# A change to a kernel

A Trainium2 kernel in raw Bass. Each change is traced through the code before it is run; then its result is given, and at the end why.

## The inputs

From the reference program:

~~~python
D_MODEL = 1024
BATCH = 1
SEQ = 256
DEPTH = 1
HEAD_DIM = 64
MIX_WIDTH = D_MODEL
ATTN_HEADS = 6
ATTN_KV_HEADS = 2
ATTN_GROUP = ATTN_HEADS // ATTN_KV_HEADS
ATTN_WIDTH = ATTN_HEADS * HEAD_DIM
ATTN_KV_WIDTH = ATTN_KV_HEADS * HEAD_DIM
WINDOW = 128
BLOCK_Q = 128
N_BUCKETS = 32
MAX_EXACT = N_BUCKETS // 2
MAX_DISTANCE = WINDOW
RWKV_HEADS = 6
RWKV_HEAD_DIM = 64
RWKV_WIDTH = RWKV_HEADS * RWKV_HEAD_DIM
D_DECAY_LORA = 32
D_AAA_LORA = 32
D_MV_LORA = 16
D_GATE_LORA = 64
RWKV_SHIFT_COLS = 3 * RWKV_WIDTH + D_DECAY_LORA + D_AAA_LORA + D_GATE_LORA
MEM_TOKENS = 256
MEM_HEADS = 4
MEM_WIDTH = MIX_WIDTH - ATTN_WIDTH - RWKV_WIDTH
IN_BASE = ATTN_WIDTH + 2 * ATTN_KV_WIDTH + RWKV_SHIFT_COLS + MEM_WIDTH
D_FF = 2816
CONV_WIDTH = 3
EPS = 1e-6
GN_EPS = 64e-5
L2_EPS = 1e-12
MOBA_HEADS = 8
MOBA_HEAD_DIM = 64
MOBA_BLOCK = 256
MOBA_TOPK = 3
MOBA_Q_CHUNK = 64
DIFF_HEADS = 4
DIFF_HEAD_DIM = 64
ATTN_Q_BLOCK = 128
ROPE_THETA = 10000.0
N_GROUPS = 4
EXPERT_TOPK = 2
def setup_inputs(seed=0):
    out = dict(first_inputs(seed))
    for name, value in second_inputs(seed + 1).items():
        if name != "x":
            out[name + "_2"] = value
    return out
def setup_inputs(seed=0):
    import zlib
    import numpy as np
    out = dict(_drawn_inputs(seed))
    spreads = {}
    factors = {'attn_q_norm': 3.748,
     'attn_k_norm': 3.945,
     'attn_sinks': 8.0,
     'rwkv_w2': 2.744,
     'rwkv_k_k': 3.917,
     'rwkv_ln_b': 7.286,
     'mem_norm_g': 5.857,
     'mem_q_norm': 8.0,
     'mem_k_norm': 8.0,
     'conv_b': 3.394,
     'b_ada_2': 3.362,
     'norm1_g_2': 8.0,
     'lambda_q1_2': 8.0,
     'lambda_k1_2': 8.0,
     'lambda_q2_2': 3.106,
     'lambda_k2_2': 7.409,
     'diff_subln_g_2': 8.0,
     'norm2_g_2': 7.447,
     'b_group_2': 8.0,
     'b_expert_2': 22.271,
     'final_g_2': 8.266}
    for name, (base, spread) in spreads.items():
        noise = np.random.default_rng([zlib.crc32(name.encode()), seed]).standard_normal(out[name].shape)
        drawn = base * np.exp(spread * noise) if base else spread * noise
        out[name] = jnp.asarray(drawn.astype(out[name].dtype))
    for name, factor in factors.items():
        out[name] = (out[name] * factor).astype(out[name].dtype)
    return out
~~~

## The kernel

This version passes the check below. Parts that the changes do not touch are left out, as marked.

~~~python
import math
import numpy as np
import concourse.bass as bass
from concourse import mybir
T = 256
D = 1024
NEG = -1.0e30
LAM0 = 0.8 - 0.6 * math.exp(-0.3 * 0)
NSLOT = 32
NE = 32
def const_layout():
    names = [("ident", 128), ("ones", 128), ("perm", 128), ("cos", 256), ("sin", 256),
# ... lines 13 to 78 left out
END = object()
# ... lines 80 to 102 left out
        self.eng, self.seen = eng, {}
    def wait_ge(self, sem, value):
        if self.seen.get(id(sem), 0) < value:
            self.eng.wait_ge(sem, value)
            self.seen[id(sem)] = value
def block_kernel(nc, A, out):
    from contextlib import ExitStack
    F = mybir.dt.float32
# ... lines 111 to 115 left out
    MUL, ADD, SUB, MAX, MIN, EQ = ALU.mult, ALU.add, ALU.subtract, ALU.max, ALU.min, ALU.is_equal
# ... lines 117 to 120 left out
    with ctx:
        s = {n: ctx.enter_context(nc.semaphore("s_" + n)) for n in SEMS}
        def sb(name, off, n, dt=F):
            if off + n > 53208:
                raise ValueError(name)
            return nc.alloc_sbuf_tensor_at(name, [128, n], dt, offset=BASE + 4 * off)[:, :]
        def v(ap, n):
            return ap.rearrange("p (n t) -> p n t", n=n)
        def bc(ap, shape):
            return ap.to_broadcast(shape)
        psum_all = ctx.enter_context(nc.psum_tensor("ps", [128, 4096], F))[:, :]
        psum = [psum_all[:, 512 * i:512 * i + 512] for i in range(8)]
        scratch = nc.dram_tensor("bias_scratch", [6, 384], F, kind="Internal")
        RB, P1 = 12288, 31904
        slot = [sb(f"w{i}", 4096 * i, 4096) for i in range(6)]
# ... lines 136 to 138 left out
        modc = sb("modc", 27552, 32)
# ... lines 140 to 194 left out
        Moff = sb("moff", RB + 5376, 768)
        XZ = sb("xz", RB + 6144, 1536)
        T1 = sb("t1", RB + 7680, 768)
# ... lines 198 to 204 stand in the diff
        ab = [sb(f"ab{z}", 36000 + 5632 * z, 5632, R) for z in range(2)]
        Uz = [sb(f"uz{i}", 47264 + 1032 * i, 1032) for i in range(2)]
# ... lines 207 to 214 stand in the diff
        P2 = [sb(f"sd{i}", 46752 + 512 * i, 512) for i in range(3)]
        PT2 = [sb(f"pd{i}", 48288 + 512 * i, 512) for i in range(2)]
        om = [sb(f"om{z}", 49824 + 1024 * z, 1024, R) for z in range(2)]
# ... lines 218 to 251 left out
        pk = sml(120, 24)
# ... lines 253 to 285 left out
        plist2.append((sink[:, 0:6], bc(A["attn_sinks"], [128, 6])))
        for i, name in enumerate(("lambda_q1_2", "lambda_k1_2", "lambda_q2_2", "lambda_k2_2")):
            plist2.append((lamv[:, 64 * i:64 * i + 64], bc(A[name], [128, 64])))
        for i, vec in enumerate((A["norm2_g_2"], A["b_ada_2"][:, 3072:4096], A["b_ada_2"][:, 4096:5120])):
            plist2.append((pk[:, 8 * i:8 * i + 8], vec.rearrange("a (p k) -> (a p) k", p=128)))
        N_PAR, N_PAR2 = 16 * len(plist), 16 * len(plist2)
        def wcols(ap, c0, n, at=0):
            k = ap.shape[0] // 128
            return (lambda sl: sl[:, at:at + k * n].rearrange("p (k n) -> p k n", k=k)), ap[:, c0:c0 + n].rearrange("(k p) n -> p k n", p=128)
        w_in, w_kv, w_ada = A["w_in"][0, :, :], A["w_mem_kv"][0, :, :], A["w_ada_2"][0, :, :]
        w_o, w_up, w_dn = A["w_out"][0, :, :], A["w_up"][0, :, :], A["w_down"][0, :, :]
        w_in2, w_o2 = A["w_in_2"][0, :, :], A["w_out_2"][0, :, :]
        class Chunk:
            def __init__(self, name, parts, slot_no, before, tok):
                self.name, self.parts, self.slot_no, self.before, self.tok = name, parts, slot_no, before, tok
                self.ap = SLOTS[slot_no]
        SLOTS = slot + more
        chunks, held, counts = {}, {}, [0] * 9
        def place(name, slot_no, *parts):
            counts[slot_no] += 16 * len(parts)
            chunks[name] = Chunk(name, parts, slot_no, held.get(slot_no), (s[f"ring{slot_no}"], counts[slot_no]))
# ... lines 307 to 328 stand in the diff
                *[(("in2", i), (wcols(w_in2, 512 * c, 512),)) for i, c in enumerate(ORD2)],
# ... lines 330 to 336 stand in the diff
                    (lambda sl: v(sl, 2), A["w_down_2"][0, e, :, :].rearrange("(z p c) n -> p z (c n)", z=2, c=2))]
        for e_ in range(NE):
            for z, part in enumerate(expert_parts(e_)):
                place(("ex", e_, z), (2, 0, 6, 7, 1, 3, 4, 5, 8)[(3 * e_ + z) % 9], part)
        halves = [(("up", c), chunks["up", c].ap[:, 2048 * z:2048 * z + 2048].rearrange("p (k n) -> p k n", k=8)) for c in range(11) for z in range(2)]
        for c in range(6):
            k = 4 if c < 5 else 2
            w = chunks["down", c].ap[:, 0:1024 * k].rearrange("p (k n) -> p k n", k=k)
            halves += [(("down", c), w[:, :, 512 * z:512 * z + 512]) for z in range(2)] if c < 5 else [(("down", c), w)]
        for name, k in [(("in2", i), 8) for i in range(10)] + [(("pm", 0), 4), (("pd", 0), 4)] + [(("out2", i), 8) for i in range(2)]:
            n = 4096 // k
            halves += [(name, chunks[name].ap.rearrange("p (k n) -> p k n", k=k)[:, :, n // 2 * z:n // 2 * z + n // 2]) for z in range(2)]
        HALF0 = {"up": 0, "down": 22, "in2": 33, "pm": 53, "pd": 55, "out2": 57}
# ... lines 350 to 353 left out
        def used(name):
            if name[0] in HALF0:
                return s["split"], 2 * (HALF0[name[0]] + 2 * name[1] + (1 if name == ("down", 5) else 2))
            if name[0] == "in":
                return {0: (s["qp"], 1), 1: (s["rp"], 3), 2: (s["qp"], 2), 3: (s["qp"], 4), 4: (s["rp"], 5)}[name[1]]
            if name[0] == "kv":
                return s["qp"], 6
            if name[0] == "ada":
                return ada_done(name[1]) if name[1] < 11 else (s["ada_sum"], 9)
            if name[0] == "out":
                return s["wo_mm"], 3 + name[1]
            return (s["m_dn"], name[1] + 1) if name[2] == 2 else (s["m_gu"], name[1] + 1)
        free = {b: [] for b in range(8)}
        kv, ka, kp_ = Count(), Count(), Count()
        def take(q, b):
            for w in free[b]:
                q.wait_ge(*w)
            return psum[b]
# ... lines 372 to 384 left out
        def norm_sc(q, n, src, rdy, junk, hs=(0, 1)):
            e = q.eng
            for h in hs:
                for w in rdy[h]:
                    q.wait_ge(*w)
                q.wait_ge(s["nsc"], 4 * n + 2 * h)
                e.activation(junk, src[:, h, :], ACT.Square, accum_out=nss[:, 2 * n + h:2 * n + h + 1]).then_inc(s["nsc"], 1)
                q.wait_ge(s["nve"], 6 * n + 3 * h + 2)
                e.activation(nss[:, 2 * n + h:2 * n + h + 1], nrr[:, 2 * n + h:2 * n + h + 1], ACT.Sqrt).then_inc(s["nsc"], 1)
        def by_k(a):
            return a.rearrange("p (n k) -> p k n", k=8)
        def norm_ve(q, n, src, dst, after=(), hs=(0, 1), order=None):
# ... lines 397 to 411 left out
        def feat_pe(q, n, src, freed, hs=(0, 1)):
# ... lines 413 to 421 left out
        def feat_ve(q, n, dst, gcol, sem, parts=None, hs=(0, 1)):
            e = q.eng
            for h in hs:
                for k in range(0, 8, 4):
# ... lines 426 to 428 left out
                    e.tensor_tensor(o, v(psum[FB[n][i]], 4), bc(gcol[:, k:k + 4].unsqueeze(2), [128, 4, 128]), MUL).then_inc(s[sem], 1)
                if parts is not None:
                    for k in range(0, 8, 4):
                        hi, lo = (v(p, 8)[:, k:k + 4, 128 * h:128 * h + 128] for p in parts)
                        q.wait_ge(s["nhi"], 4 * (n - 2) + 2 * h + k // 4 + 1)
                        e.tensor_tensor(lo, v(dst, 8)[:, k:k + 4, 128 * h:128 * h + 128], hi.bitcast(F), SUB).then_inc(s["nlo"], 1)
        def hi_sc(q, n, src, parts, sem, per, hs=(0, 1)):
            for h in hs:
                for k in range(0, 8, 4):
# ... lines 438 to 440 left out
                    q.eng.activation(v(parts[0], 8)[sl], v(src, 8)[sl], ACT.Copy).then_inc(s["nhi"], 1)
# ... lines 442 to 450 left out
        def rpair_pe(q, n):
            b = n % 3
            take(q, b)
            for h, tile in enumerate(PAIRS[n]):
                c, c0 = R_AT[tile]
                ch = chunks["in", c]
                q.wait_ge(*ch.tok)
# ... lines 458 to 478 left out
        QPAIRS = [(0, 1, ("in", 0), 256, 0), (2, 3, ("in", 3), 0, 1), (4, 5, ("in", 3), 256, 2), (6, 7, ("kv", 0), 0, 0)]
# ... lines 480 to 482 left out
        def qpair_pe(q, n):
            i, _, name, c0, b = QPAIRS[n]
            q.wait_ge(*chunks[name].tok)
# ... lines 486 to 496 left out
        def qpair_sc(q, n):
            i, _, _, _, b = QPAIRS[n]
# ... lines 499 to 546 left out
        def bias_pe(q):
            q.wait_ge(s["par2"], N_PAR2)
# ... lines 549 to 572 left out
        def lam1_ve(q):
            e = q.eng
            lv_ = lamv.rearrange("p (a z k) -> p a z k", a=2, z=2)
            q.wait_ge(s["par2"], N_PAR2)
# ... lines 577 to 595 left out
        def hsum_ve(q, n, b, dst, scale, eps, floor=None):
            e = q.eng
            q.wait_ge(s["hs_mm"], n + 1)
            if floor is None:
                e.tensor_scalar(dst[0:16, 0:256], psum[b][0:16, 0:256], scale, eps, MUL, ADD).then_inc(s["hs_v"], 1)
            else:
                e.tensor_scalar(dst[0:16, 0:256], psum[b][0:16, 0:256], floor, None, MAX).then_inc(s["hs_v"], 1)
            q.wait_ge(s["hs_v"], 2 * n + 1)
            e.reciprocal(dst[0:16, 256:512], dst[0:16, 0:256]).then_inc(s["hs_v"], 1)
        def hsum_sc(q, n, dst):
            q.wait_ge(s["hs_v"], 2 * n + 2)
            q.eng.activation(dst[0:16, 0:256], dst[0:16, 256:512], ACT.Sqrt).then_inc(s["hs_r"], 1)
        def spread(q, o, i, src):
            return mm(q, o, C["OHB"][0:16, 128 * i:128 * i + 128], src[0:16, 0:256])
        def rq_ve(q):
# ... lines 611 to 615 left out
            q.wait_ge(s["par2"], N_PAR2)
# ... lines 617 to 641 left out
        cpv = v(cpad, 8)
        def cpad_ve(q):
            q.eng.memset(cpad, 0.0).then_inc(s["cp"], 1)
        def cpad_sc(q):
            q.wait_ge(s["cp"], 1)
            q.wait_ge(s["par_v"], 1)
            q.eng.activation(cpv[:, :, 0:1].rearrange("p k o -> p (k o)"), col("c_2", 0, 8), ACT.Silu).then_inc(s["cp"], 1)
        def ada_gp(q):
            e, w = q.eng, v(chunks["ada", 0].ap, 8)
            q.wait_ge(*chunks["ada", 0].tok)
            q.wait_ge(s["cp"], 2)
            for k in range(8):
                e.tensor_tensor(w[:, k, :], w[:, k, :], bc(cpv[:, k, 0:1], [128, 512]), MUL).then_inc(s["ada_k"], 1)
            for k in range(0, 8, 2):
                q.wait_ge(s["ada_k"], k + 2)
                e.tensor_tensor(w[:, k, :], w[:, k, :], w[:, k + 1, :], ADD).then_inc(s["ada_k"], 1)
            for k in (0, 4):
                q.wait_ge(s["ada_k"], 10 + k // 2)
                e.tensor_tensor(w[:, k, :], w[:, k, :], w[:, k + 2, :], ADD).then_inc(s["ada_k"], 1)
            q.wait_ge(s["ada_k"], 14)
            q.wait_ge(s["hs_mm"], 2)
            q.wait_ge(s["rq_mm"], 3)
            e.tensor_tensor(acc[0], w[:, 0, :], w[:, 4, :], ADD).then_inc(s["ada_k"], 1)
        def ada_ve(q, i):
            e, w = q.eng, v(chunks["ada", i].ap, 8)
            q.wait_ge(*chunks["ada", i].tok)
            q.wait_ge(s["cp"], 2)
# ... lines 669 to 675 stand in the diff
            for k in range(1, 8):
# ... lines 677 to 705 stand in the diff
                t = mm(q, o, ones, acc[i])
            else:
                for g in range(4):
                    t = mm(q, o[:, g:g + 1], acc[i][:, 128 * g:128 * g + 128], ones[:, 0:1])
# ... lines 710 to 716 stand in the diff
        def adaquarters_pe(q, o):
            q.wait_ge(*ada_done(11))
            for j in range(4):
                t = mm(q, o[32 * j:32 * j + 32, :], ones[:, 0:32], lacc_of(10 + j // 2)[:, 256 * (j % 2):256 * (j % 2) + 256])
            t.then_inc(s["ada_sum"], 1)
        def adagate_ve(q, i, b, sums):
            g = gb[0][:, 512 * (i % 2):512 * (i % 2) + 512]
            q.wait_ge(s["ada_sum"], sums)
            q.wait_ge(s["gb"], 80)
            q.eng.tensor_tensor(g, psum[b], g, ADD).then_inc(s["ada"], 1)
        UNITS = [("mem", pr, blk) for pr in range(2) for blk in range(2)] + [("win", pr, blk) for pr in range(3) for blk in range(2)]
        NA = len(UNITS)
        A1_STEPS = 3 * NA + 6
# ... lines 730 to 732 left out
        def steps(of):
            n = [0]
            for kind, *_ in UNITS:
# ... lines 736 to 790 left out
        def attn_ve(q, g):
            e = q.eng
            u = unit1_at(g)
            if u is not None:
# ... lines 795 to 807 left out
                e.tensor_reduce(st[:, 0:2], v(psum_all[:, 0:1024], 2)[:, :, 0:w], AX.X, MAX, negate=True).then_inc(s["a1_mx"], 1)
# ... lines 809 to 815 left out
            if u is not None:
# ... lines 817 to 825 left out
                e.tensor_tensor(P, P, bc(st[:, 4:6].unsqueeze(2), [128, 2, w]), MUL).then_inc(s["a1_n"], 1)
        def attn_sc(q, g):
# ... lines 828 to 848 left out
            if u is not None:
                kind, pr, blk, nk, w, P, st = unit1_of(u)
                q.wait_ge(s["a1_o"], u + 1)
                e.activation(catv[:, (6 if kind == "mem" else 0) + pr, 128 * blk:128 * blk + 128], psum[3][:, 0:128], ACT.Copy).then_inc(s["a1_c"], 1)
# ... lines 853 to 872 left out
        LORA = [(0, 32, sg, "rwkv_w0"), (32, 32, av, "rwkv_a0"), (64, 64, gg, None)]
# ... lines 874 to 893 left out
        def lora_pe(q, z):
            p0, k_, dst, bn = LORA[z]
            q.wait_ge(s["r_lt"], 3)
            q.wait_ge(s["par2"], N_PAR2)
# ... lines 898 to 908 left out
        def lora_sc(q, z):
            p0, k_, dst, bn = LORA[z]
# ... lines 911 to 1017 left out
        def vt_ve(q):
            e = q.eng
            for c in range(2):
# ... lines 1021 to 1027 left out
                e.tensor_tensor(VT[:, 384 * c:384 * c + 384].rearrange("p (h k) -> p h k", h=6), b, bc(m.unsqueeze(2), [128, 6, 64]), ADD).then_inc(s["r_T"], 1)
        def bt_sc(q):
            q.wait_ge(s["band"], 3)
            for z, dst in enumerate((BT, KT_)):
                q.wait_ge(s["r_mm"], RN["bt", z])
                q.eng.activation(dst, rbank("bt", z)[:, 0:384], ACT.Copy).then_inc(s["r_bt"], 1)
        def rwkv_gp(q):
# ... lines 1035 to 1049 left out
            for lv in range(1, 5):
                for a in range(2):
                    q.wait_ge(s["r_mm"], RN["u", lv, a])
                    e.tensor_copy(T1s[:, 6 * a:6 * a + 6, :], bc(C["Ic"].unsqueeze(1), [128, 6, 64])).then_inc(s["r_i"], 1)
# ... lines 1054 to 1292 left out
        def rwkv_ve(q):
# ... lines 1294 to 1302 left out
            def norm(c, b):
                o = b[:, 0:384].rearrange("p (h k) -> p h k", h=6)
                q.wait_ge(s["r_ya"], 2 * c + 2)
                e.tensor_tensor(yn[c].rearrange("p (h k) -> p h k", h=6), o, bc(yss[:, 12 * c + 6:12 * c + 12].unsqueeze(2), [128, 6, 64]), MUL).then_inc(s["r_yv"], 1)
            def gate(c, b):
                q.wait_ge(s["r_mm"], RN["tr", c])
                t = slice(128 * c, 128 * c + 128)
                for i in range(3):
                    e.scalar_tensor_tensor(out=bsv[:, i, t], in0=b[:, 128 * i:128 * i + 128], scalar=col("rwkv_ln_w", i), in1=bsv[:, i, t],
                                           op0=MUL, op1=ADD).then_inc(s["r_n"], 1)
                q.wait_ge(s["r_n"], 4 * c + 3)
                q.wait_ge(s["r_lo"], 9)
                e.tensor_tensor(bsv[:, :, t], bsv[:, :, t], ggv[:, :, t], MUL).then_inc(s["r_n"], 1)
# ... lines 1316 to 1325 left out
            for k in range(4):
# ... lines 1327 to 1329 left out
                for dst, mask, z in ((MBs[:, sl, :], C["SUc"], 0), (XZs[:, sl, 1, :], C["L1Tc"], 0), (XZs[:, sl, 0, :], C["LMc"][:, 0:64], 1)):
                    e.copy_predicated(dst, bc(i32(mask).unsqueeze(1), [128, 3, 64]), b[:, :, z, :]).then_inc(s["r_d"], 1)
# ... lines 1332 to 1373 left out
        def wout_pe(q, h):
            if h == 0:
                q.wait_ge(s["a1_c"], NA)
            q.wait_ge(s["r_n"], 4 * h + 4)
            for c in range(2):
                w = v(chunks["out", c].ap, 8)
                q.wait_ge(*chunks["out", c].tok)
# ... lines 1381 to 1384 left out
                    if k % 4 == 3 and k < 7:
                        yield
# ... lines 1387 to 1394 stand in the diff
        def beside_pe(q):
            yield from qpair_pe(q, 2)
# ... lines 1397 to 1407 left out
            for i in (4, 5):
                adasum_pe(q, i, take(q, i - 2))
                free[i - 2] = [(s["ada"], i - 3)]
# ... lines 1411 to 1413 left out
        def beside_sc(q):
            for _ in range(4):
                yield
            qpair_sc(q, 2)
            for _ in range(4):
# ... lines 1419 to 1431 left out
        def beside_ve(q):
            def two(cond):
                next(cond, END)
                next(cond, END)
            first, second = ada_ve(q, 1), ada_ve(q, 2)
# ... lines 1437 to 1450 left out
            rest = [ada_ve(q, i) for i in range(3, NVEC)]
            for g in range(A1_STEPS):
                attn_ve(q, g)
                if g < 24:
                    next(rest[g // 8], END)
                yield
            yield
# ... lines 1458 to 1466 stand in the diff
            for _ in other:
                pass
# ... lines 1469 to 1479 left out
        def split_sc(q, j, pieces=(0, 1)):
            if j >= len(halves):
                return
            name, src = halves[j]
            q.wait_ge(*chunks[name].tok)
            q.wait_ge(*(half_done(j - 3) if j > 2 else (s["npe"], 12) if j == 2 else (s["r_n"], 8)))
            for z in pieces:
                ks = ksplit(j)[z]
                q.eng.activation(half_w(j)[0][:, ks, :], src[:, ks, :], ACT.Copy).then_inc(s["hi"], 1)
        def split_ve(q, j, pieces=(0, 1)):
            if j >= len(halves):
                return
            src, w = halves[j][1], half_w(j)
            for z in pieces:
                ks = ksplit(j)[z]
                q.wait_ge(s["hi"], 2 * j + z + 1)
                q.eng.tensor_tensor(w[1][:, ks, :], src[:, ks, :], w[0][:, ks, :].bitcast(F), SUB).then_inc(s["split"], 1)
# ... lines 1497 to 1506 left out
        def fshift_ve(q, n, dst, gcol, shift, parts=None, hs=(0, 1)):
            for h in hs:
                for z in range(2):
# ... lines 1510 to 1516 left out
                    if parts is not None:
                        hi, lo = (v(p, 8)[:, 4 * z:4 * z + 4, 128 * h:128 * h + 128] for p in parts)
                        q.wait_ge(s["nhi"], 4 * (n - 2) + i + 1)
                        q.eng.tensor_tensor(lo, v(dst, 8)[:, 4 * z:4 * z + 4, 128 * h:128 * h + 128], hi.bitcast(F), SUB).then_inc(s["nlo"], 1)
        def fshift_sc(q, n, dst, gcol, shift, parts=None, hs=(0, 1)):
            for h in hs:
                for z in range(2):
# ... lines 1524 to 1532 left out
                    if parts is not None:
                        q.wait_ge(s["fs_a" if z else "fs_v"], 2 * (n - 3) + h + 1)
                        q.eng.activation(v(parts[0], 8)[:, 4 * z:4 * z + 4, 128 * h:128 * h + 128], o, ACT.Copy).then_inc(s["nhi"], 1)
# ... lines 1536 to 1609 left out
                for z in range(2):
                    part(5, h, z).then_inc(s["dn_mm"], 1)
                    free[DB[2 * h + z]] = [(s["x_ffn"], 2 * h + z + 1)]
# ... lines 1613 to 1621 stand in the diff
                q.wait_ge(s["dn_mm"], 2 * h + z + 1)
                q.eng.tensor_tensor(o, psum[DB[2 * h + z]], o, ADD).then_inc(s["x_ffn"], 1)
# ... lines 1624 to 1643 stand in the diff
            q.eng.scalar_tensor_tensor(out=mods[:, 8:16], in0=modc[:, 24:32], scalar=1.0, in1=pk[:, 0:8], op0=ADD, op1=MUL).then_inc(s["md"], 1)
        GMv = v(GM, 16)
        Qv = [v(t, 4) for t in Q]
# ... lines 1647 to 1654 left out
        for f, *_ in UNITS2:
# ... lines 1656 to 1746 left out
        def proj2_sc(q):
            e = q.eng
            for g in PIECES:
# ... lines 1750 to 1780 left out
                        t = e.activation(P[:, hd, :], psum[hd][:, 0:w], ACT.Exp, bias=st[:, hd:hd + 1], accum_out=st[:, 2 + hd:3 + hd])
                    t.then_inc(s["t_e"], 1)
                if g == 81:
# ... lines 1784 to 1790 stand in the diff
            for g in PIECES:
                u = unit_at(g - 1)
                if u is not None:
# ... lines 1794 to 1800 left out
                    e.tensor_reduce(st2[u % 3][:, 0:2], v(psum_all[:, 0:1024], 2)[:, :, 0:w], AX.X, MAX, negate=True).then_inc(s["t_mx"], 1)
# ... lines 1802 to 1808 left out
                if u is not None:
# ... lines 1810 to 1815 left out
                    if kind == "moba":
                        e.tensor_tensor(P, P, bc(rc.unsqueeze(2), [128, 2, w]), MUL).then_inc(s["t_n"], 1)
# ... lines 1818 to 1832 left out
                if g == 77:
                    q.wait_ge(s["t_c"], NU)
                    e.tensor_tensor(sq3, OD, OD, MUL).then_inc(s["od_sq"], 1)
# ... lines 1836 to 1841 stand in the diff
        mgv = v(mg, 8)
        MB_ = {("m", z, n): (2 * z + 4 * z + n // 2 + 2) % 8 for z in range(2) for n in range(0, 8, 2)}
        ALL2 = [(s["t_c"], NU), (s["t_l"], 8)]
        def merge_pe(q, z, src):
            for n in range(0, 8, 2):
# ... lines 1847 to 1850 left out
                for h in range(2):
                    t = proj3(q, psum[b][:, 256 * h:256 * h + 256], half_w(j), 128 * (n % 4 + h), src, 4)
# ... lines 1853 to 1872 left out
        def mix_ve(q):
# ... lines 1874 to 1890 left out
            for n in range(0, 8, 2):
# ... lines 1892 to 1898 left out
                e.scalar_tensor_tensor(out=mgr[1][:, o], in0=mg[:, o], scalar=0.5, in1=mgr[0][:, o].bitcast(F), op0=MUL, op1=SUB).then_inc(s["mg_lo"], 1)
# ... lines 1900 to 1924 left out
        def out2_ve(q, ns):
# ... lines 1926 to 1928 left out
            for n in ns:
                c, h = n // 2, n % 2
                for z in range(2 if n == 3 else 1):
                    a, w = (512 * c + 256 * z, 256) if n == 3 else (512 * c, 512)
                    o, done = x[:, h, a:a + w], 2 * n + 2 * z
                    q.wait_ge(s["o2_mm"], 2 if c == 0 else 3 + h + z)
                    q.wait_ge(s["x_mix"], done)
                    e.tensor_tensor(gt[:, 0:w], psum[5 if z else OB[n]][:, a - 512 * c:a - 512 * c + w], gb[0][:, a:a + w], MUL).then_inc(s["x_mix"], 1)
                    q.wait_ge(s["x_mix"], done + 1)
# ... lines 1938 to 1941 left out
        def router_gp(q):
            e = q.eng
            q.wait_ge(s["mg_lo"], 4)
# ... lines 1945 to 1988 left out
        def first_max(q, src, n, key, dst, mx, kt, km):
            e, sv = q.eng, s["rt_v"]
            q.wait_ge(sv, rw.n)
            e.tensor_reduce(mx, src, AX.X, MAX).then_inc(sv, rw.up())
            q.wait_ge(sv, rw.n)
            e.tensor_tensor(kt, src, bc(mx, [128, 2, n]), EQ).then_inc(sv, rw.up())
            q.wait_ge(sv, rw.n)
            e.tensor_tensor(kt, kt, bc(key.unsqueeze(1), [128, 2, n]), MUL).then_inc(sv, rw.up())
# ... lines 1997 to 1999 left out
            e.tensor_tensor(dst, kt, bc(km, [128, 2, n]), EQ).then_inc(sv, rw.up())
        def router_ve(q):
# ... lines 2002 to 2007 left out
            e.tensor_tensor(em.rearrange("p b (g n) -> p b g n", g=4), lgv[:, :, 4:36].rearrange("p b (g n) -> p b g n", g=4),
                            bc(of.unsqueeze(3), [128, 2, 4, 8]), ADD).then_inc(sv, rw.up())
# ... lines 2010 to 2026 left out
        def weights_ve(q):
# ... lines 2028 to 2031 left out
            e.tensor_tensor(ee1, ee1, bc(zz1, [128, 2, 32]), MUL).then_inc(sv, rw.up())
# ... lines 2033 to 2041 left out
            e.tensor_tensor(Ww, Ww, bc(tot, [128, 2, 32]), MUL).then_inc(sv, rw.up())
            q.wait_ge(sv, rw.n)
        def router_sc(q):
            e = q.eng
            for n, (src, mx, nm, ee, zz) in enumerate(((lgv[:, :, 0:4], mxg, nmg, eeg, gw), (em, mx1, nm1, ee1, zz1))):
# ... lines 2047 to 2049 left out
                for i in range(2):
                    e.activation(ee[:, i, :], src[:, i, :], ACT.Exp, bias=nm[:, i, :], accum_out=zz[:, i, :]).then_inc(s["rt_e"], 1)
# ... lines 2052 to 2062 left out
        def moe_sp(q, table):
            for e_ in range(NE):
                for z in range(3):
                    ch = table["ex", e_, z]
                    if ch.before is not None:
                        q.wait_ge(*ch.before)
                    for dst, src in ch.parts:
                        q.eng.dma_start(dst(ch.ap), src).then_inc(ch.tok[0], 16)
        def moe_pe(q, table, first):
# ... lines 2072 to 2093 left out
            def gate_up(e_):
# ... lines 2095 to 2099 left out
                q.wait_ge(*cg.tok)
                q.wait_ge(*cu.tok)
# ... lines 2102 to 2108 left out
            def down(e_):
# ... lines 2110 to 2119 left out
                q.wait_ge(*cd.tok)
# ... lines 2121 to 2157 left out
        def moe_sc(q):
            e = q.eng
            def gather(n):
# ... lines 2161 to 2166 left out
                e.activation(xgv[n // 8 % 2][:, k, :], psum[ROT["g", n]][:, 0:128], ACT.Identity, scale=mods[:, 8 + k:9 + k],
                             bias=modc[:, 16 + k:17 + k]).then_inc(s["m_xg_a"], 1)
# ... lines 2169 to 2193 left out
        def moe_ve(q, first):
# ... lines 2195 to 2201 left out
            def places(m):
                q.wait_ge(s["m_pw_v"], m - 1)
                q.wait_ge(s["m_g_mm"], 8 * m - 8)
                e.tensor_tensor(Pv[m % 2], bc(rk[:, :, 4 * m:4 * m + 4].unsqueeze(3), [128, 2, 4, 32]),
                                bc(C["iota"].unsqueeze(1).unsqueeze(1), [128, 2, 4, 32]), EQ).then_inc(s["m_P"], 1)
            def weights(m):
                q.wait_ge(s["m_P"], m + 1)
                q.wait_ge(s["m_pw_t"], m)
                e.tensor_tensor(Pw.rearrange("p (b e s) -> p b e s", b=2, e=4), Pv[m % 2],
                                bc(Ww[:, :, 4 * m:4 * m + 4].unsqueeze(3), [128, 2, 4, 32]), MUL).then_inc(s["m_pw_v"], 1)
# ... lines 2212 to 2214 left out
            def gather(n):
# ... lines 2216 to 2221 left out
                e.tensor_scalar(xgv[n // 8 % 2][:, k, :], psum[ROT["g", n]][:, 0:128], mods[:, 8 + k:9 + k], modc[:, 16 + k:17 + k], MUL, ADD).then_inc(s["m_xg_v"], 1)
# ... lines 2223 to 2258 left out
        def rounds(q, body, me, last=None):
# ... lines 2260 to 2262 left out
            with eng.If(n > NSLOT):
                with eng.Fori(NSLOT, n, NSLOT):
                    if me is None:
                        eng.wait_ge(s["done"], 3)
# ... lines 2267 to 2269 left out
                        eng.sem_clear(s["done"])
                        for i in range(3):
                            eng.sem_inc(s[f"go{i}"], 1)
                    else:
                        eng.sem_inc(s["done"], 1)
# ... lines 2275 to 2302 left out
        def _(e):
# ... lines 2304 to 2307 left out
            for ch in chunks.values():
                if ch.name in ADA_LATE:
                    continue
                if ch.before is not None:
# ... lines 2312 to 2319 stand in the diff
            outv = out.rearrange("a (b p) d -> p (a b) d", p=128)
            for i in range(2):
# ... lines 2322 to 2325 left out
        def _(e):
            q = Queue(e)
            for d, src in plist:
                e.dma_start(d, src).then_inc(s["par"], 16)
            e.dma_start(v(Xm, 2), A["mem"].rearrange("a (b p) d -> p (a b) d", p=128)).then_inc(s["mem"], 16)
            e.dma_start(cst2, A["consts"][:, CA:CW]).then_inc(s["cst2"], 16)
            norm_sc(q, 0, x, [[(s["x"], 16)]] * 2, junk1)
            norm_sc(q, 1, v(Xm, 2), [[(s["mem"], 16)]] * 2, junk1)
# ... lines 2334 to 2348 left out
            va_sc(q)
            qpair_sc(q, 1)
# ... lines 2351 to 2361 stand in the diff
            down_sc(q)
            rdy3 = [[(s["x_ffn"], 2)], [(s["x_ffn"], 4)]]
            norm_sc(q, 3, x, rdy3, psum_all[:, 3072:4096], (0,))
            split_sc(q, 33)
            split_sc(q, 34, (0,))
            fshift_sc(q, 3, ht2, mods[:, 0:8], modc[:, 0:8], hb, (0,))
            split_sc(q, 34, (1,))
            norm_sc(q, 3, x, rdy3, psum_all[:, 1024:2048], (1,))
            fshift_sc(q, 3, ht2, mods[:, 0:8], modc[:, 0:8], hb, (1,))
# ... lines 2371 to 2375 left out
            norm_sc(q, 4, x, rdy4, junk3, (0,))
            norm_sc(q, 4, x, rdy4, junk3, (1,))
            fshift_sc(q, 4, ht3, mods[:, 8:16], modc[:, 16:24])
# ... lines 2379 to 2385 left out
        def _(e):
# ... lines 2387 to 2409 left out
            r_ve(q)
            bsum_ve(q)
# ... lines 2412 to 2417 stand in the diff
            split_ve(q, 1)
            wout_ve(q, 1)
            norm_ve(q, 2, x, xn1, hs=(1,))
            feat_ve(q, 2, ht2, col("ffn_norm_g", 0, 8), "ft2", hb, (1,))
# ... lines 2422 to 2428 stand in the diff
            q.wait_ge(s["md"], 1)
            fshift_ve(q, 3, ht2, mods[:, 0:8], modc[:, 0:8], hb, (0,))
            xffn_ve(q, 1)
            split_ve(q, 34)
# ... lines 2433 to 2439 stand in the diff
            out2_ve(q, (3,))
            fshift_ve(q, 4, ht3, mods[:, 8:16], modc[:, 16:24], None, (0,))
            norm_ve(q, 4, x, X2, (), (1,), by_k)
            fshift_ve(q, 4, ht3, mods[:, 8:16], modc[:, 16:24], None, (1,))
# ... lines 2444 to 2448 left out
        def _(e):
            q = Queue(e)
            for d, src in plist2:
                e.dma_start(d, src).then_inc(s["par2"], 16)
# ... lines 2453 to 2455 left out
            e.dma_start(gb[0], bc(A["b_ada_2"][:, 2048:3072], [128, 1024])).then_inc(s["gb"], 16)
            for j in range(4):
                e.dma_start(gq[32 * j:32 * j + 32, :], bc(A["b_ada_2"][:, 5120 + 256 * j:5376 + 256 * j], [32, 256])).then_inc(s["gb"], 16)
            rwkv_gp(q)
            q.wait_ge(s["npe"], 12)
# ... lines 2461 to 2467 stand in the diff
        def _(e):
            q = Queue(e)
# ... lines 2470 to 2477 left out
            q.wait_ge(s["par2"], N_PAR2)
# ... lines 2479 to 2486 left out
            for _ in qpair_pe(q, 0):
                pass
# ... lines 2489 to 2495 left out
            for _ in qpair_pe(q, 1):
                pass
# ... lines 2498 to 2501 left out
            for n, _ in enumerate(wout_pe(q, 1)):
                if n == 1:
                    feat_pe(q, 2, xn1, ft2, hs=(0,))
# ... lines 2505 to 2512 stand in the diff
            mix_pe(q)
            out2_pe(q)
# ... lines 2515 to 2520 left out
            moe_pe(q, chunks, True)
# ... lines 2522 to 2541 left out
~~~

## The check

Each version is built for the chip and then run in the instruction-level simulator with its race detector on. The run must end, and the outputs must be finite and agree with the reference within bounds. A version can fail by a data race, a semaphore race, a deadlock, NaN or inf, wrong values, a read of memory that it has not written, or a refusal by the build. The simulator fills memory that was never written with NaN and refuses most reads of bytes that still belong to an earlier tile.

## Change 1, to the kernel above

~~~diff
--- before.py
+++ after.py
@@ -198,7 +198,9 @@
         rhs_b = sb("rhs", RB + 8448, 384)
         sa_b = sb("sa", RB + 8832, 384)
         ysq = sb("ysq", RB + 9216, 384)
-        acc = [sb(f"acc{i}", o, 512) for i, o in enumerate((43568, 52384, 44080, 47264, 47776, 48288))]
+        acc67 = sb("acc67", 51376, 1024)
+        acc = [sb(f"acc{i}", o, 512) for i, o in enumerate((43568, 52400, 44080, 47264, 47776, 48288))]
+        acc += [acc67[:, 0:512], acc67[:, 512:1024]]
         xn1 = sb("xn1", RB + 8192, 2048)
         sp_r = [[sb(f"sp{i}{z}", RB + 4096 * i + 2048 * z, 2048, R) for z in range(2)] for i in range(3)]
         hb = [sb(f"hb{z}", P1 + 2048 * z, 2048, R) for z in range(2)]
@@ -207,8 +209,7 @@
         Ub = [sb(f"ub{i}", 49328 + 1024 * i, 1024) for i in range(2)]
         xn2 = sb("xn2", 47264, 2048)
         ht2 = sb("ht2", 49312, 2048)
-        junk2 = sb("junk2", 51360, 1024)
-        lacc = slot[1][:, 1536:4096]
+        lacc = slot[1][:, 1536:3584]
         Q = [sb(f"q{i}", 36000 + 1024 * i, 1024) for i in range(6)]
         rt = sb("rt", 42144, 512)
         GM = sb("gm", 42656, 4096)
@@ -307,22 +308,18 @@
             held[slot_no] = name
         NVEC = 6
         def ada_done(i):
-            return (s["ada_d"], 8 * i) if 0 < i < NVEC else (s["ada_k"], 15 * max(i - 4, 1))
+            return (s["ada_d"], 8 * i) if i else (s["ada_k"], 15)
         def ada(i):
             return ("ada", i), wcols(w_ada, 512 * i, 512)
         for slot_no, (name, part) in [(0, (("in", 0), wcols(w_in, 1664, 512))), (1, (("in", 1), wcols(w_in, 1024, 512))),
                                       (2, (("in", 2), wcols(w_in, 512, 512))), (1, (("in", 4), wcols(w_in, 1536, 128))),
                                       (0, (("in", 3), wcols(w_in, 0, 512))), (1, (("kv", 0), wcols(w_kv, 0, 512))),
                                       (2, ada(0)), (0, ada(1)), (2, ada(2)), (0, ada(3)), (1, ada(4)), (2, ada(5)),
-                                      (0, (("out", 0), wcols(w_o, 0, 512))), (1, (("out", 1), wcols(w_o, 512, 512)))]:
+                                      (0, (("out", 0), wcols(w_o, 0, 512))), (1, (("out", 1), wcols(w_o, 512, 512))), (2, ada(6)), (6, ada(7))]:
             place(name, slot_no, part)
-        ADA_ROWS = {i: ((0, 3), (3, 6), (6, 8)) if i < 11 else ((0, 2), (2, 4), (4, 6), (6, 8)) for i in range(6, 12)}
+        ADA_ROWS = ((0, 3), (3, 6), (6, 8))
         def ada_rows(i, a, b):
             return lambda sl: v(sl[:, 0:512 * (b - a)], b - a), w_ada[128 * a:128 * b, 512 * i:512 * i + 512].rearrange("(k p) n -> p k n", p=128)
-        for i in range(6, 12):
-            name = ("ada", i)
-            chunks[name] = Chunk(name, [ada_rows(i, a, b) for a, b in ADA_ROWS[i]], 1, held[1], (s["ada_w"], 48 * (i - 5) + 16 * (i == 11)))
-            held[1] = name
         ORD2 = (2, 0, 1, 3, 4, 5, 6, 7, 8, 9)
         late = [*[(("up", i), (wcols(w_up, 256 * i, 256), wcols(w_up, 2816 + 256 * i, 256, 2048))) for i in range(11)],
                 *[(("down", i), (wcols(w_dn[512 * i:min(512 * i + 512, 2816), :], 0, 1024),)) for i in range(6)],
@@ -330,7 +327,11 @@
                 (("pm", 0), (wcols(A["w_proj_moba_2"][0, :, :], 0, 1024),)), (("pd", 0), (wcols(A["w_proj_diff_2"][0, :, :], 0, 1024),)),
                 *[(("out2", i), (wcols(w_o2, 512 * i, 512),)) for i in range(2)]]
         for i, (name, parts) in enumerate(late):
-            place(name, 1 if name == ("out2", 1) else 2 - 2 * (i % 2), *parts)
+            if i == 11:
+                for n in range(8, 12):
+                    chunks["ada", n] = Chunk(("ada", n), [ada_rows(n, a, b) for a, b in ADA_ROWS], 1, held[1], (s["ada_w"], 48 * (n - 7)))
+                    held[1] = ("ada", n)
+            place(name, (2, 0, 1)[i % 3] if i < 11 else 1 if name == ("out2", 1) else 2 * (i % 2), *parts)
         def expert_parts(e):
             return [(lambda sl: v(sl, 8), A["w_gate_2"][0, e, :, :].rearrange("(p k) n -> p k n", p=128)),
                     (lambda sl: v(sl, 8), A["w_up_2"][0, e, :, :].rearrange("(p k) n -> p k n", p=128)),
@@ -669,7 +670,7 @@
             if i == 2:
                 q.wait_ge(s["hs_mm"], 2)
                 q.wait_ge(s["rq_mm"], 3)
-            elif i > 2:
+            elif i in (3, 4, 5):
                 q.wait_ge(s["qp"], 6)
             e.tensor_scalar(acc[i], w[:, 0, :], cpv[:, 0, 0:1], None, MUL).then_inc(s["ada_d"], 1)
             yield
@@ -677,29 +678,28 @@
                 q.wait_ge(s["ada_d"], 8 * i - 8 + k)
                 e.scalar_tensor_tensor(out=acc[i], in0=w[:, k, :], scalar=cpv[:, k, 0:1], in1=acc[i], op0=MUL, op1=ADD).then_inc(s["ada_d"], 1)
                 yield
+        ADA_LATE = [("ada", i) for i in range(8, 12)]
         def lacc_of(i):
-            return lacc[:, 512 * (i - 6):512 * (i - 6) + 512] if i < 11 else slot[1][:, 1024:1536]
-        ADA_LATE = [("ada", i) for i in range(6, 12)]
+            return lacc[:, 512 * (i - 8):512 * (i - 8) + 512]
         def ada_late_gp(q, i):
-            e, ch = q.eng, chunks["ada", i]
-            o, done = lacc_of(i), 15 * (i - 5)
-            for z, ((a, b), (dst, src)) in enumerate(zip(ADA_ROWS[i], ch.parts)):
-                n, w = b - a, dst(ch.ap)
-                q.wait_ge(*(used(ch.before) if i == 6 and z == 0 else (s["ada_k"], done)))
-                e.dma_start(w, src).then_inc(ch.tok[0], 16)
-                q.wait_ge(ch.tok[0], ch.tok[1] - 16 * (len(ch.parts) - 1 - z))
-                for k in range(n):
-                    e.tensor_tensor(w[:, k, :], w[:, k, :], bc(cpv[:, a + k, 0:1], [128, 512]), MUL).then_inc(s["ada_k"], 1)
-                q.wait_ge(s["ada_k"], done + n)
-                if z:
-                    e.tensor_tensor(o, o, w[:, 0, :], ADD).then_inc(s["ada_k"], 1)
-                else:
-                    e.tensor_tensor(o, w[:, 0, :], w[:, 1, :], ADD).then_inc(s["ada_k"], 1)
-                done += n + 1
-                for k in range(2 if z == 0 else 1, n):
-                    q.wait_ge(s["ada_k"], done)
-                    e.tensor_tensor(o, o, w[:, k, :], ADD).then_inc(s["ada_k"], 1)
-                    done += 1
+            ch = chunks["ada", i]
+            for z, (a, b) in enumerate(ADA_ROWS):
+                dst, src = ch.parts[z]
+                q.wait_ge(*(used(ch.before) if i == 8 and z == 0 else (s["ada_d"], 8 * i - 8 + a)))
+                q.eng.dma_start(dst(ch.ap), src).then_inc(ch.tok[0], 16)
+        def ada_late_ve(q):
+            for i in range(8, 12):
+                ch, o = chunks["ada", i], lacc_of(i)
+                for z, (a, b) in enumerate(ADA_ROWS):
+                    w = ch.parts[z][0](ch.ap)
+                    q.wait_ge(ch.tok[0], ch.tok[1] - 16 * (2 - z))
+                    for k in range(a, b):
+                        if k == 0:
+                            q.eng.tensor_scalar(o, w[:, 0, :], cpv[:, 0, 0:1], None, MUL).then_inc(s["ada_d"], 1)
+                        else:
+                            q.wait_ge(s["ada_d"], 8 * i - 8 + k)
+                            q.eng.scalar_tensor_tensor(out=o, in0=w[:, k - a, :], scalar=cpv[:, k, 0:1], in1=o, op0=MUL, op1=ADD).then_inc(s["ada_d"], 1)
+                    yield
         def adasum_pe(q, i, o):
             q.wait_ge(*ada_done(i))
             if i in (4, 5):
@@ -710,7 +710,7 @@
             t.then_inc(s["ada_sum"], 1)
         def adapair_pe(q, i, o):
             q.wait_ge(*ada_done(i + 1))
-            m = lacc[:, 512 * (i - 6):512 * (i - 6) + 1024].rearrange("p (n k) -> p k n", k=8)
+            m = (acc67 if i == 6 else lacc[:, 0:1024]).rearrange("p (n k) -> p k n", k=8)
             for k in range(8):
                 t = mm(q, o[:, k:k + 1], m[:, k, :], ones[:, 0:1])
             t.then_inc(s["ada_sum"], 1)
@@ -1387,8 +1387,8 @@
                 t.then_inc(s["wo_mm"], 1)
                 free[b] = [(s["x1"], b + 1)]
                 yield
-        def wout_ve(q, h):
-            for c in range(2):
+        def wout_ve(q, h, cs=(0, 1)):
+            for c in cs:
                 o = x[:, h, 512 * c:512 * c + 512]
                 q.wait_ge(s["wo_mm"], 2 * h + c + 1)
                 q.eng.tensor_tensor(o, psum[2 * h + c], o, ADD).then_inc(s["x1"], 1)
@@ -1458,9 +1458,6 @@
             for i in (4, 5):
                 adagate_ve(q, i, i - 2, i - 3)
                 yield
-            for _ in range(4):
-                yield
-            wout_ve(q, 0)
         def weave(lead, other):
             for _ in lead:
                 next(other, END)
@@ -1613,9 +1610,11 @@
         def down_sc(q):
             for j in range(25, 33):
                 split_sc(q, j)
-        def down_ve(q):
+        def down_ve(q, late_ada):
             for j in range(25, 33):
                 split_ve(q, j)
+                if j > 25 and j % 2 == 0:
+                    next(late_ada)
         def xffn_ve(q, h):
             for z in range(2):
                 o = x[:, h, 512 * z:512 * z + 512]
@@ -1624,20 +1623,19 @@
         def mods_ve(q):
             q.wait_ge(s["ada_sum"], 6)
             q.eng.tensor_tensor(modc[:, 0:16], psum[7][:, 0:16], col("b_ada_2", 0, 16), ADD).then_inc(s["ada"], 1)
+            q.wait_ge(s["ada_sum"], 7)
+            q.wait_ge(s["par2"], N_PAR2)
+            q.eng.tensor_tensor(modc[:, 16:24], psum[7][:, 16:24], pk[:, 8:16], ADD).then_inc(s["ada"], 1)
             q.wait_ge(s["ada"], 3)
             q.eng.scalar_tensor_tensor(out=mods[:, 0:8], in0=modc[:, 8:16], scalar=1.0, in1=col("norm1_g_2", 0, 8), op0=ADD, op1=MUL).then_inc(s["md"], 1)
         def mods2_pe(q):
-            b = take(q, 6)
-            for i in (6, 8):
-                adapair_pe(q, i, b[:, 4 * i - 24:4 * i - 16])
+            adapair_pe(q, 8, take(q, 6)[:, 0:8])
             free[6] = [(s["ada"], 5)]
             adaquarters_pe(q, take(q, 7)[:, 0:256])
             free[7] = [(s["ada"], 6)]
         def mods2_ve(q):
             q.wait_ge(s["ada_sum"], 9)
-            q.wait_ge(s["par2"], N_PAR2)
-            for z in range(2):
-                q.eng.tensor_tensor(modc[:, 16 + 8 * z:24 + 8 * z], psum[6][:, 8 * z:8 * z + 8], pk[:, 8 + 8 * z:16 + 8 * z], ADD).then_inc(s["ada"], 1)
+            q.eng.tensor_tensor(modc[:, 24:32], psum[6][:, 0:8], pk[:, 16:24], ADD).then_inc(s["ada"], 1)
             q.wait_ge(s["gb"], 80)
             q.eng.tensor_tensor(gq, psum[7][:, 0:256], gq, ADD).then_inc(s["ada"], 1)
             q.wait_ge(s["ada"], 5)
@@ -1784,7 +1782,7 @@
                     hsum_sc(q, 2, rs3)
                 if g % 4 == 0 and 0 < g <= 80:
                     split_sc(q, 35 + g // 4)
-        def proj2_ve(q):
+        def proj2_ve(q, late_ada):
             e = q.eng
             cosb = bc(C["cos"].unsqueeze(1), [128, 2, 256])
             sinb = bc(C["sin"].unsqueeze(1), [128, 2, 256])
@@ -1836,6 +1834,8 @@
                     e.tensor_scalar(g8, col("diff_subln_g_2"), 1.0 - LAM0, None, MUL).then_inc(s["od_sq"], 1)
                 if g == 80:
                     hsum_ve(q, 2, 0, rs3, 1.0 / 128, 1e-6)
+                if g % 8 == 3:
+                    next(late_ada, END)
                 if g % 4 in (1, 2) and 0 < g // 4 <= 20:
                     split_ve(q, 35 + g // 4, (g % 4 - 1,))
         odv = [v(p, 4) for p in odr]
@@ -2312,8 +2312,11 @@
                     q.wait_ge(*used(ch.before))
                 elif ch.slot_no in (3, 4, 5, 8):
                     q.wait_ge(s["o2_mm"], 5)
-                elif ch.slot_no in (6, 7):
+                elif ch.slot_no == 7:
                     q.wait_ge(s["mg_lo"], 4)
+                if ch.slot_no == 6:
+                    q.wait_ge(*((s["r_n"], 8) if ch.name[0] == "ada" else (s["mg_lo"], 4)))
+                    q.wait_ge(s["a1_c"], NA)
                 for dst, src in ch.parts:
                     e.dma_start(dst(ch.ap), src).then_inc(ch.tok[0], 16)
             rounds(q, lambda w: moe_sp(w, again), None, lambda w: w.wait_ge(s["f_v"], 12))
@@ -2351,11 +2354,11 @@
             bt_sc(q)
             weave(rwkv_sc(q), beside_sc(q))
             rdy2 = [[(s["x1"], 2)], [(s["x1"], 4)]]
-            norm_sc(q, 2, x, rdy2, junk2, (0,))
+            norm_sc(q, 2, x, rdy2, psum_all[:, 2048:3072], (0,))
             split_sc(q, 0)
             hi_sc(q, 2, ht2, hb, "ft2", 1, (0,))
             split_sc(q, 1)
-            norm_sc(q, 2, x, rdy2, junk2, (1,))
+            norm_sc(q, 2, x, rdy2, psum_all[:, 2048:3072], (1,))
             hi_sc(q, 2, ht2, hb, "ft2", 1, (1,))
             split_sc(q, 2)
             up_sc(q)
@@ -2412,6 +2415,10 @@
             bonus_ve(q)
             vt_ve(q)
             weave(rwkv_ve(q), beside_ve(q))
+            for i in (6, 7):
+                for _ in ada_ve(q, i):
+                    pass
+                wout_ve(q, 0, (i - 6,))
             norm_ve(q, 2, x, xn1, hs=(0,))
             split_ve(q, 0)
             feat_ve(q, 2, ht2, col("ffn_norm_g", 0, 8), "ft2", hb, (0,))
@@ -2422,7 +2429,8 @@
             mods_ve(q)
             split_ve(q, 2)
             up_ve(q)
-            down_ve(q)
+            late_ada = ada_late_ve(q)
+            down_ve(q, late_ada)
             xffn_ve(q, 0)
             norm_ve(q, 3, x, xn2, hs=(0,))
             split_ve(q, 33)
@@ -2433,7 +2441,7 @@
             norm_ve(q, 3, x, xn2, hs=(1,))
             fshift_ve(q, 3, ht2, mods[:, 0:8], modc[:, 0:8], hb, (1,))
             split_ve(q, 35)
-            proj2_ve(q)
+            proj2_ve(q, late_ada)
             mix_ve(q)
             out2_ve(q, (0, 1, 2))
             norm_ve(q, 4, x, X2, (), (0,), by_k)
@@ -2461,7 +2469,7 @@
             q.wait_ge(s["r_zf"], 4)
             for u in Uz:
                 e.memset(v(u, 4)[:, :, 0:2], 0.0).then_inc(s["u_z"], 1)
-            for i in range(6, 12):
+            for i in range(8, 12):
                 ada_late_gp(q, i)
             router_gp(q)
         @block.tensor
@@ -2505,8 +2513,9 @@
             take(q, 7)
             for i in range(4):
                 adasum_pe(q, i, psum[7][:, 4 * i:4 * i + 4])
-            free[7] = [(s["ada"], 3)]
             feat_pe(q, 2, xn1, ft2, hs=(1,))
+            adapair_pe(q, 6, psum[7][:, 16:24])
+            free[7] = [(s["ada"], 4)]
             up_pe(q)
             down_pe(q, lambda: feat_pe(q, 3, xn2, ft3, hs=(0,)))
             proj2_pe(q)
~~~

### Trace

1. Hunks in order.
- `acc67` new at word 51376 (1024 words); `acc[1]` moves to 52400; `acc[6]`, `acc[7]` are the halves of `acc67`.
- `junk2` removed; `lacc` shrinks to `slot[1][:, 1536:3584]`.
- `ada_done(i)` becomes `ada_d` ≥ 8i for i > 0; `ada(6)` placed in slot 2, `ada(7)` in slot 6; `ADA_ROWS` becomes one tuple.
- `up` chunks rotate over slots 2, 0, 1; chunks ada 8 to 11 chained on slot 1 at i = 11; later chunks but `("out2", 1)` use `2 * (i % 2)`.
- `ada_ve`: the `qp` wait only for i in 3, 4, 5.
- Late ada arithmetic moves to VectorE (`ada_late_ve`, semaphore `ada_d`); `ada_late_gp` only issues DMAs.
- `adapair_pe` reads `acc67` or `lacc[:, 0:1024]`.
- `wout_ve` takes `cs`; `wout_ve(q, 0)` leaves `beside_ve`.
- `down_ve` and `proj2_ve` step `late_ada`.
- `mods_ve` reads `psum[7][:, 16:24]`; `mods2_pe` and `mods2_ve` keep pair 8 only.
- Sync queue: new waits for slot 6.
- `norm_sc` n = 2 writes its junk to `psum_all[:, 2048:3072]`.
- Vector main runs `ada_ve` 6 and 7; tensor main adds `adapair_pe(q, 6, ...)` and `free[7]` = `ada` 4.

2. Space. `acc67` covers 51376 to 52400. `acc[1]` covers 52400 to 52912, under the 53208 limit. `Ub[1]` ends at 49328 + 2048 = 51376, `ht2` at 51360, and `om[1]` (49824 + 1024 to 51872) is used much later. Other early tenants of 51376 to 52912 are in lines left out.

3. `ada_d` counts. `ada_ve(i)` gives 8 increments, so i = 1 to 7 end at 56. `ada_late_ve` for i = 8 waits 57 at k = 1 and 63 at k = 7, and ends at 64; i = 11 ends at 88 = `ada_done(11)`. For i = 6 the waits run 41 to 47, continuing from 40. The values match.

4. Late DMAs against VectorE. `ada_late_gp` for i = 8: z = 0 waits `used(("up", 8))`, since slot 1 takes up 2, 5, 8; that is `split` 2·(16 + 2) = 36. z = 1 waits `ada_d` 59, when k = 0, 1, 2 have read the rows; z = 2 waits 62; i = 9, z = 0 waits 64. Each DMA overwrites columns within `sl[:, 0:1536]` only after their readers finish. `ada_w` runs 16, 32, 48 for i = 8 and ends at 192, with one DMA in flight. `lacc` lies above column 1536, and its first write follows the DMA that followed `used(up 8)`. This closes.

5. Generator steps. There are 12 yields. `down_ve` steps at j = 26, 28, 30, 32: four. `proj2_ve` steps at g % 8 == 3. `PIECES` reaches g = 81, so g = 3, 11, ..., 59 supply the other eight if it is consecutive; its definition is left out. The call site of `mods2_pe` is left out too, so its place relative to g = 59 cannot be read.

6. Slot rotation. up 0 in slot 2 waits `used(ada 6)` = `ada_d` 48; up 1 in slot 0 waits `wo_mm` 3; up 2 in slot 1 waits `wo_mm` 4. down 0 (i = 11) takes slot 2 after up 9, and down 1 takes slot 0 after up 10. The last chunk on slot 2 is i = 29, `("out2", 0)`; `("out2", 1)` waits `used(ada 11)` = `ada_sum` 9. `ada_sum` counts two gate sums, four column sums (6), pair 6 (7), pair 8 (8), quarters (9). The constant agrees.

7. Can the sync queue and `ada_ve(7)` block each other? ada 7 waits `r_n` 8 and `a1_c` NA, both met by `rwkv_ve` and the attention before the new loop. VectorE then runs `ada_ve(6)`, `wout_ve(q, 0, (0,))`, `ada_ve(7)`, `wout_ve(q, 0, (1,))`. The `wo_mm` 1 and 2 they need depend on chunks out 0 and 1, issued before ada 6. The first expert chunk on slot 6 now has `before` = ada 7 and still waits `mg_lo` 4. No cycle appears.

8. Semaphore `ada` and bank 7. Gates give 1, 2; `mods_ve` gives 3 and 4; `mods2_ve` gives 5 and 6, matching `free[6]` and `free[7]`. The `mods[:, 0:8]` op waits 3, which covers `modc[:, 8:16]`.

9. Do TensorE and VectorE meet in bank 7? The tensor queue now runs: four `adasum_pe` into `psum[7][:, 0:16]` (`ada_sum` 3 to 6), `feat_pe(q, 2, xn1, ft2, hs=(1,))`, then `adapair_pe(q, 6, psum[7][:, 16:24])`. The only wait in `adapair_pe` is `ada_done(7)` = `ada_d` 56, met long before. The vector queue runs `norm_ve` h = 1, `feat_ve(... (1,))`, then `mods_ve`, whose first read is `q.wait_ge(s["ada_sum"], 6)` followed by `psum[7][:, 0:16]`. That read waits 6, not 7. Its place after `feat_ve` h = 1 orders it after the transposes of `feat_pe` h = 1, but `adapair_pe` comes after those transposes. In the other direction, `adapair_pe` does not call `take` and waits on neither `ada` 3 nor anything VectorE raises in `mods_ve`. So eight matmuls write columns 16 to 23 of bank 7 on all 128 partitions, and nothing orders them with the VectorE read of columns 0 to 15 of the same bank. The Trainium skill, "PSUM — Partial Sum Buffer", states that two engines on one bank and quadrant collide even on disjoint columns, and that the guard must go by bank. The `ada_sum` 7 wait stands only before the second read. This is an unordered pair in one bank, visible in printed lines on every schedule.

10. Junk into banks 4 and 5. `norm_sc` n = 2 writes fp32 to `psum_all[:, 2048:3072]` from ScalarE, a legal writer. h = 0 waits `x1` 2 and `nsc` 8. `x1` 2 follows all of `rwkv_ve` and `beside_ve` on the vector queue, so VectorE readers of those banks were issued earlier. h = 1 waits `x1` 4. If `FB[2]` uses bank 4 or 5, `feat_ve` h = 0 could overlap this write; `FB` is left out. The two junk writes are separated by the `nsc` 10 wait.

11. Removed `wout_ve(q, 0)` in `beside_ve`: its `wo_mm` waits move with it, and `x1` still reaches 2 before `norm_ve` h = 0. `acc67` is written by `ada_ve` 6 and 7 before `adapair_pe` reads it, through `ada_d` 56. `up_pe` takes bank 7 only after `ada` 4, which follows both reads.

12. Weighing. Semaphore counts, slot chains and space agree, and no deadlock shows. The fault found is step 9: the write of `adapair_pe(q, 6, ...)` into bank 7 and the first read of `mods_ve` from bank 7 have no ordering, since `feat_ve` h = 1 only orders the read behind the earlier transposes. It comes just after norm 2, before any late-ada step. The junk write of step 10 is a second possible conflict of the same kind that rests on unprinted lines. The forecast is a data race, a PSUM bank conflict on bank 7.

Verdict before the run: it fails with a data race (chance of passing: 22 in 100).

### Result

The version failed with a data race.

~~~text
PsumBankConflict: PSUM bank conflict (core 0): DVE READ(ps) and the earlier PE WRITE(ps) both use PSUM bank 7, partitions 0-31, and nothing orders them: the earlier instruction is PE instruction #969 and engine DVE is only synchronized with PE instructions through #961.
Prior Instruction I-5725 :  PE Matmult out=[dt.float32@ps_set+3607:[[4096, 128], [1, 1]]] in=[dt.float32@cst_55_set+128:[[2432, 128], [1, 1]], dt.float32@acc67_123_set+7:[[1024, 128], [8, 128]]] start_tensor_calc=True stop_tensor_calc=True tile_size=(128, 128) tile_position=(0, 0)  update:S[s_ada_sum]++1
Current Instruction I-2691 : DVE TensorTensor wait:S[s_ada_sum]>=6 out=[dt.float32@modc_58_set:[[32, 128], [1, 16]]] in=[dt.float32@ps_set+3584:[[4096, 128], [1, 16]], dt.float32@par_56_set+128:[[384, 128], [1, 16]]] op=AluOpType.add  update:S[s_ada]++1
~~~

## Trying a fix

Step 9 found it. PE instruction #969 is the last of the eight matmuls of `adapair_pe(q, 6, ...)`, with `acc67` as input; DVE instruction I-2691, the first read of `mods_ve`, waits only `s_ada_sum` 6 and knows PE through #961. That read must wait for 7.

~~~diff
--- before.py
+++ after.py
@@ -1622,7 +1622,6 @@
                 q.eng.tensor_tensor(o, psum[DB[2 * h + z]], o, ADD).then_inc(s["x_ffn"], 1)
         def mods_ve(q):
-            q.wait_ge(s["ada_sum"], 6)
+            q.wait_ge(s["ada_sum"], 7)
             q.eng.tensor_tensor(modc[:, 0:16], psum[7][:, 0:16], col("b_ada_2", 0, 16), ADD).then_inc(s["ada"], 1)
-            q.wait_ge(s["ada_sum"], 7)
             q.wait_ge(s["par2"], N_PAR2)
             q.eng.tensor_tensor(modc[:, 16:24], psum[7][:, 16:24], pk[:, 8:16], ADD).then_inc(s["ada"], 1)
~~~

Count 7 is raised by the last matmul of pair 6, so both VectorE reads of bank 7 follow every write there. TensorE reaches it without `mods_ve`: `ada_d` 56 and the inputs of `feat_pe` precede it on VectorE, so no cycle arises. Counts and space stay. The junk of h = 1 waits `x1` 4, behind `feat_ve` h = 0. The left-out place of `mods2_pe` against g = 59, and tenants of slot 6 and `acc67`, remain the risk. Chance of passing: 72 in 100.

The patched version passed the check.

The run confirms that the moved wait closes the conflict on bank 7 and that nothing hidden behind it fails; the patched version was not run on a chip. The patch cures the fault and gives up only the unordered overlap itself. Putting `adapair_pe(q, 6, ...)` in bank 6, as before the change, would also keep it apart from the first read of `mods_ve`, but whether bank 6 is free at the new place rests on left-out lines. The forecast's remaining risks, the place of `mods2_pe` and the tenants of slot 6 and `acc67`, rested on left-out lines.

## Why change 1 failed

The rule, from the Trainium skill, "PSUM — Partial Sum Buffer": two engines on one bank and quadrant must be ordered, even on disjoint columns. The same page has matmuls complete in program order, so the increment on the last one covers all eight.

The same read stood in the passing kernel. There pair 6 went to bank 6 in `mods2_pe`, and `free[7] = [(s["ada"], 3)]` made the next `take` of bank 7 wait for the read.

On a chip (not run), an overlap in time raises `PSUM_COLLISION` and can give wrong values in `modc[:, 0:16]`, by that page.

The trace in hindsight. Step 9 decided it, and it holds. Its order behind the `feat_pe` h = 1 transposes rested on left-out waits in `feat_ve`; synchronization through #961 likely matches it. Steps 2, 5, 10 and 11 (`up_pe` taking bank 7) also rested on left-out lines. Step 10 is wrong that `feat_ve` h = 0 could overlap the junk write of h = 1: that write waits `x1` 4, which `wout_ve(q, 1)` raises behind `feat_ve` h = 0 on the vector queue. Step 6 is wrong that `("out2", 0)` is the last chunk on slot 2: it is the last one there from `late`, and expert chunks follow it on that slot. The patched version keeps the junk write to `psum_all[:, 2048:3072]` of step 10, the place of `acc67` and the `late_ada` steps unchanged, and the check finds no fault in them.

To carry over. When a change adds a matmul into spare columns of a PSUM bank that another engine already uses, check that every access by that engine to the bank in the quadrants that the matmul writes, other columns included, is ordered either after the new matmul or before it.
